# A change to a kernel

A Trainium2 kernel in raw Bass. Each change is traced through the code before it is run; then its result is given, and at the end why.

## The inputs

From the reference program:

~~~python
D_MODEL = 1024
BATCH = 1
SEQ = 1024
DEPTH = 1
DEC_BATCH = 8
DEC_SEQ = 1
PAST_LEN = 8192
PAGE_SIZE = 128
CHUNK = 128
A_WIDTH = D_MODEL
A_HEADS = 8
A_HEAD_DIM = A_WIDTH // A_HEADS
B_WIDTH = D_MODEL
B_GROUPS = 8
CONV_W = 3
FFN_HIDDEN = ((8 * D_MODEL // 3 + 255) // 256) * 256
EPS = 1e-6
IN_COLS = 2 * A_WIDTH + 3 * B_WIDTH + 2 * D_MODEL
SPLITS = (A_WIDTH, 2 * A_WIDTH, 2 * A_WIDTH + B_WIDTH, 2 * A_WIDTH + 2 * B_WIDTH,
          2 * A_WIDTH + 3 * B_WIDTH, 2 * A_WIDTH + 3 * B_WIDTH + D_MODEL)
kernel_name = "hybrid_sgu_shortconv_decoder_step"
_drawn_inputs = setup_inputs
def setup_inputs(seed: int = 0) -> dict:
    key = jax.random.key(seed)
    ks = jax.random.split(key, 24)
    f32 = jnp.float32
    nrm = lambda k, shape, s: (jax.random.normal(k, shape, f32) * s)
    gain = lambda k, shape: (1.0 + 0.05 * jax.random.normal(k, shape, f32))
    return {
        "x_prompt": nrm(ks[0], (BATCH, SEQ, D_MODEL), 1.0),
        "x_sample": nrm(ks[1], (DEC_BATCH, DEC_SEQ, D_MODEL), 1.0),
        "state_conv": nrm(ks[2], (DEPTH, DEC_BATCH, CONV_W - 1, B_WIDTH), 0.5),
        "mix_pre_g": gain(ks[3], (DEPTH, D_MODEL)),
        "mix_post_g": gain(ks[4], (DEPTH, D_MODEL)),
        "w_in": nrm(ks[5], (DEPTH, D_MODEL, IN_COLS), D_MODEL ** -0.5),
        "sgu_ln_g": gain(ks[6], (DEPTH, A_WIDTH)),
        "sgu_ln_b": nrm(ks[7], (DEPTH, A_WIDTH), 0.02),
        "w_s": nrm(ks[8], (DEPTH, A_HEADS, CHUNK, CHUNK), CHUNK ** -0.5),
        "b_s": 1.0 + nrm(ks[9], (DEPTH, A_HEADS, CHUNK), 0.1),
        "conv_w": nrm(ks[10], (DEPTH, CONV_W, B_WIDTH), CONV_W ** -0.5),
        "w_a_out": nrm(ks[11], (DEPTH, A_WIDTH, D_MODEL), A_WIDTH ** -0.5),
        "w_b_out": nrm(ks[12], (DEPTH, B_WIDTH, D_MODEL), B_WIDTH ** -0.5),
        "w_o": nrm(ks[13], (DEPTH, D_MODEL, D_MODEL), D_MODEL ** -0.5),
        "ffn_pre_g": gain(ks[14], (DEPTH, D_MODEL)),
        "ffn_post_g": gain(ks[15], (DEPTH, D_MODEL)),
        "w_gate": nrm(ks[16], (DEPTH, D_MODEL, FFN_HIDDEN), D_MODEL ** -0.5),
        "w_up": nrm(ks[17], (DEPTH, D_MODEL, FFN_HIDDEN), D_MODEL ** -0.5),
        "w_down": nrm(ks[18], (DEPTH, FFN_HIDDEN, D_MODEL), FFN_HIDDEN ** -0.5),
    }
def setup_inputs(seed=0):
    import zlib
    import numpy as np
    out = dict(_drawn_inputs(seed))
    spreads = {}
    factors = {'sgu_ln_b': 2.875}
    for name, (base, spread) in spreads.items():
        noise = np.random.default_rng([zlib.crc32(name.encode()), seed]).standard_normal(out[name].shape)
        drawn = base * np.exp(spread * noise) if base else spread * noise
        out[name] = __import__('jax').numpy.asarray(drawn.astype(out[name].dtype))
    for name, factor in factors.items():
        out[name] = (out[name] * factor).astype(out[name].dtype)
    return out
~~~

## The kernel

This version passes the check below. Parts that the changes do not touch are left out, as marked.

~~~python
from contextlib import ExitStack
import numpy as np
import concourse.bass as bass
from concourse import mybir
D = 1024
SEQ = 1024
NS = 8
KT = D // 128
FFN = 2816
EPS = 1e-6
CS = 258
CP = 260
# ... lines 13 to 19 left out
SLOT_A = [7, 5, 6, 0, 4, 1, 2, 3]
# ... lines 21 to 43 left out
for r, (b, _) in enumerate(RUNS):
# ... lines 45 to 61 left out
def used(b, pos):
# ... lines 63 to 65 left out
    return done(run, max(i for i, n in enumerate(QORDER[b]) if n // 2 == pos // 2))
# ... lines 67 to 76 left out
    return used(b - 1, places(b - 1).index(place))
def lo_at(b, pos):
    return HI_AT[b] + 1 + (pos if b in QORDER else LO_ORDER.index(pos))
def kps(b):
    n = max(b - B_D, 0) // MP
    return K_FIRST[n + 1] - K_FIRST[n] if b >= B_D else MP
def ht_set(j):
    return (1, 0)[j] if j < 2 else j
def slots_of(b):
    return SLOTS_A if b < B_B else SLOTS_B
def quarter_slot(b, q):
    return SLOT_A[q] if b < B_B else q + 4
T_HI = (5, 4, 6, 0, 7, 1, 2, 3)
V_TILES = [8, 0, 1, 2, 3, 4, 5, 6, 7]
HT_ORDER = (0, 2, 1, 3)
# ... lines 92 to 97 stand in the diff
P_OUT, P_CONV, P_LN = 0, KT, 4 * KT
P_ROWS = 5 * KT
def build(nc, x_prompt, x_sample, state_conv, mix_pre_g, mix_post_g, w_in, sgu_ln_g, sgu_ln_b, w_s,
          b_s, conv_w, w_a_out, w_b_out, w_o, ffn_pre_g, ffn_post_g, w_gate, w_up, w_down,
          y_prompt, y_sample, conv_prompt, conv_sample, v_sample):
    f32, f32r, i32 = mybir.dt.float32, mybir.dt.float32r, mybir.dt.int32
    ALU, ACT = mybir.AluOpType, mybir.ActivationFunctionType
    MUL, ADD, SUB = ALU.mult, ALU.add, ALU.subtract
    AX = mybir.AxisListType.X
    x1_dram = nc.dram_tensor("x1_dram", [9, 128, D], f32, kind="Internal").ap()
    ob_dram = nc.dram_tensor("ob_dram", [4, 128, 2, MP, CS], f32, kind="Internal").ap()
    ra_dram = nc.dram_tensor("ra_dram", [MP, 128, 4, 2, CS], f32, kind="Internal").ap()
    rb_dram = nc.dram_tensor("rb_dram", [MP, 128, 4, 2, CS], f32, kind="Internal").ap()
    hid_dram = nc.dram_tensor("hid_dram", [4, 3, 128, 2, MP, CS], f32, kind="Internal").ap()
    ht_dram = nc.dram_tensor("ht_dram", [4, 3, 128, 2, MP, CS], f32, kind="Internal").ap()
    ctx = ExitStack()
    with ctx:
        def sem(name):
            return ctx.enter_context(nc.semaphore(name))
        place = [(nc.sbuf_base + 31) // 32 * 32]
        def at(name, offset, shape, dt=f32):
            return nc.alloc_sbuf_tensor_at(name, shape, dt, offset=offset)
# ... lines 120 to 128 left out
        sa_at = take(2080)
# ... lines 130 to 149 left out
        post_gain, on_rows = q[:, :, 0, 0:256], q[:, :, 1, 0:256]
        pre2_gain = at("pre2_gain", ring_at + 6 * 2048, [128, 8, 512])[:, 0::7]
        x1n_rows = at("x1n_rows", sb_at, [128, D])
        s_a = at("s_a", sa_at, [128, 2, CS])
        s_bc = at("s_bc", sb_at, [128, 2, 2, CS])
        s_b, s_c = s_bc[:, 0], s_bc[:, 1]
        x_rows = [at(f"x_rows{n}", ring_at + 4096 * n, [128, D]) for n in range(2)]
        x_norm = [at(f"x_norm{n}", ring_at + 4096 * (2 + n), [128, D]) for n in range(2)]
        pre_gain = at("pre_gain", ring_at + 4096 * 4, [128, D])
        ws_rows = at("ws_rows", ring_at + 4096 * 5, [128, D])
        hist_rows = at("hist_rows", ring_at + 4096 * 6, [128, D])
        ln_g = at("ln_g", stage_at[1], [128, D])
        ln_b = at("ln_b", stage_at[1] + 4096, [128, D])
        v_smp = at("v_smp", q_at, [128, D])
        ws_t = at("ws_t", q_at + 4 * CS * 4, [128, D])
# ... lines 165 to 170 stand in the diff
        ident = at("ident", take(512), [128, 128])
        ones = at("ones", take(512), [128, 128])
        par = at("par", take(P_ROWS * 4), [128, P_ROWS])
        hist_at = take(512)
        hist = at("hist", hist_at, [128, KT, 2, NS])
        f_smp = at("f_smp", hist_at, [128, KT, NS])
        sum_smp = at("sum_smp", hist_at + 256, [128, NS])
        tail_at = take(320)
        tail = at("tail", tail_at, [128, 2 + NS, KT])
        small = at("small", take(192), [128, 48])
        assert place[0] <= nc.sbuf_usable_end, (place[0], nc.sbuf_usable_end)
        eps, warm = small[:, 46:47], small[:, 47:48]
        ps = ctx.enter_context(nc.psum_tensor("ps", [128, 8, 512], f32))
        def reg(r, gs):
            return ps[:, 2 * r + gs.start:2 * r + gs.stop, 0:CS]
        def slot(s, part, gs=both, kp=slice(0, MP)):
            return tp[:, s, part, gs, kp, 0:CS]
        def slot_f(s, part, gs=both, kp=slice(0, MP)):
            return tp_f[s][:, part, gs, kp, 0:CS]
        def slot_v(s, part, gs=both, kp=slice(0, MP)):
            return slot(s, part, gs, kp).bitcast(f32)
        def bank_pair(b, n=128):
            return ps[:, b:b + 2, :].rearrange("p a (k c) -> p (a k) c", c=128)[:, :, 0:n]
        def quarter(n, k_odd, m_odd):
            return stage[n][:, k_odd::2, 128 * m_odd:128 * m_odd + 128]
        def piece(s, part, gg):
            return tp_f[s][:, part, gg].rearrange("p k c -> p (k c)")[:, 0:D]
        def ring(t, b, pos, kp=MP):
            return t[:, places(b)[pos], 0:128 * kp].rearrange("p (k c) -> p k c", c=128)
        def home(t):
            tb = t // 2
            return tb % 2, tb // 2, 128 * (t % 2)
# ... lines 203 to 207 left out
        y_rows = [piece(5, u // 2, u % 2) for u in range(4)] + [t[:, :] for t in x1_late] \
            + [piece(6, part, 0) for part in range(2)] + [piece(7, 0, 0)]
# ... lines 210 to 230 left out
        w_o_hi, w_o_lo, w_o_raw = [None] * KT, [None] * KT, [None] * KT
        stage_r = at("stage_r", stage_at[0], [128, 2, D], f32r)
        stage_f = at("stage_f", stage_at[0], [128, 2, D])
        w_o_hi[0], w_o_lo[0], w_o_raw[0] = stage_r[:, 0, :], stage_r[:, 1, :], stage_f[:, 1, :]
        for m, p in O_RING.items():
            w_o_hi[m], w_o_lo[m], w_o_raw[m] = (t[:, p:p + 2, :].rearrange("p a c -> p (a c)") for t in (ring_hi, ring_lo, ring_f))
        for m, s in O_SLOT.items():
            w_o_hi[m], w_o_lo[m], w_o_raw[m] = (t.rearrange("p k c -> p (k c)")[:, 0:D]
                                                for t in (tp[:, s, 0, 1], tp[:, s, 1, 1], tp_f[s][:, 1, 1]))
        def w_ring(b, pos, kp=MP):
            if b != B_F:
                hi, lo = ring_hi[:, places(b)[pos]], ring_lo[:, places(b)[pos]]
            else:
                hi, lo = (tp[:, 2 + pos // 2, part, 0].rearrange("p k c -> p (k c)")[:, 512 * (pos % 2):512 * (pos % 2) + 512]
                          for part in range(2))
# ... lines 246 to 300 left out
        h_hi, h_lo = sem("h_hi"), sem("h_lo")
        o_in = [sem(f"o_in{m}") for m in range(KT)]
        o_hi, o_lo = sem("o_hi"), sem("o_lo")
        o_full, o_sq, o_scaled, o_packed = sem("o_full"), sem("o_sq"), sem("o_scaled"), sem("o_packed")
# ... lines 305 to 316 left out
        def rows_of(t):
            return 128 if t < 8 else NS
        @block.tensor
        def _(pe):
            def three(outs, w_h, w_l, x_h, x_l, first, last):
                ins = None
                for n, (w, x) in enumerate(((w_h, x_h), (w_h, x_l), (w_l, x_h))):
                    for o, xc in zip(outs, x):
                        ins = pe.matmul(o, w, xc, start=first and n == 0, stop=last and n == 2)
                return ins
            def turn_norm(i):
                rows = rows_of(V_TILES[i])
# ... lines 329 to 331 left out
                for k in range(KT):
                    at_k = k ^ 1 if i else k
                    ins = pe.transpose(ps[:, xn_bank(i) + k // 4, 128 * (at_k % 4):128 * (at_k % 4) + rows],
                                       x_norm[i % 2][0:rows, 128 * k:128 * k + 128], ident[0:rows, 0:rows])
                ins.then_inc(norm_turned, 1)
            def v_tile(i):
# ... lines 338 to 341 left out
                for k in range(KT):
# ... lines 343 to 346 left out
                    if t == 8:
                        x_h, x_l = smp_hi[:, k, :], smp_lo[:, k, :]
                    else:
                        b, gg, off = home(t)
                        x_h, x_l = (tp[:, SLOT_A[2 * (k % 2) + b], part, gg, k // 2, off:off + 128] for part in range(2))
                    outs = [ps[0:rows_of(t), 2 * (i % 2) + n, :] for n in range(2)]
                    w_h, w_l = ([w[:, k, 512 * n:512 * n + 512] for n in range(2)] for w in (wv_hi_t, wv_lo_t))
                    ins = three(outs, x_h, x_l, w_h, w_l, k == 0, k == KT - 1)
                ins.then_inc(v_full, 1)
            def turn_consts():
# ... lines 357 to 360 left out
                pe.transpose(ps[:, 4, 0:P_ROWS], par_rows[:, :], ident[0:P_ROWS, 0:P_ROWS])
                for k in range(KT):
                    pe.transpose(ps[:, 4, 128 + 16 * k:144 + 16 * k], hist_rows[0:2 * NS, 128 * k:128 * k + 128],
                                 ident[0:2 * NS, 0:2 * NS])
                for k in range(KT):
                    pe.transpose(ps[:, 5, NS * k:NS * k + NS], v_smp[0:NS, 128 * k:128 * k + 128], ident[0:NS, 0:NS])
                for h in range(KT):
                    ins = pe.transpose(ps[:, 6 + h // 4, 128 * (h % 4):128 * (h % 4) + 128],
                                       ws_rows[:, 128 * h:128 * h + 128], ident[:, :])
                ins.then_inc(const_turned, 1)
            def turn_bias():
                pe.wait_ge(const_copied, 3)
                pe.wait_ge(ln_in, 32)
                for h in range(KT):
                    ins = pe.matmul(ps[:, 4 + h // 4, 128 * (h % 4):128 * (h % 4) + 128], ln_b[:, 128 * h:128 * h + 128],
                                    ws_t[:, 128 * h:128 * h + 128], start=True, stop=True)
                ins.then_inc(bias_turned, 1)
            def turn_ident(times):
                for _ in range(times):
                    pe.transpose(ps[:, 0, 0:128], ident[:, :], ident[:, :])
# ... lines 381 to 389 left out
            def mix(m, r):
                for n in range(8):
                    ins = pe.matmul(ps[:, 2 * r + n // 4, 128 * (n % 4):128 * (n % 4) + 128],
                                    gv[:, n, 128 * m:128 * m + 128], ws_t[:, 128 * m:128 * m + 128], start=True, stop=True)
                ins.then_inc(mixed, 1)
            def half(r, i, pair, ready=None):
                b, gs = RUNS[r]
                n = QORDER[b][i]
                outs = [ps[:, 2 * pair + c, 0:CS] for c in range(gs.start, gs.stop)]
                for a in range(2):
                    pos = 2 * (n // 2) + a
                    pe.wait_ge(w_lo, lo_at(b, pos))
                    if ready:
                        pe.wait_ge(*ready(2 * a + n % 2))
                    w_h, w_l = w_ring(b, pos)
                    s = quarter_slot(b, 2 * a + n % 2)
                    for kp in range(kps(b)):
                        ins = three(outs, w_h[:, kp], w_l[:, kp],
                                    *([tp[:, s, part, c, kp, 0:CS] for c in range(gs.start, gs.stop)] for part in range(2)),
# ... lines 409 to 419 left out
            def product(r, p):
# ... lines 421 to 424 left out
                elif p == 5:
                    pe.wait_ge(c11_done, SIDX[r])
                elif p == 6:
                    pe.wait_ge(u1_done, SIDX[r])
                elif RUNS[r - 1][0] != b:
                    bank_free(r - 1, PBANK[p])
                pair, s = PBANK[p], slots_of(b)[p]
                outs = [ps[:, 2 * pair + c, 0:CS] for c in range(gs.start, gs.stop)]
                w_h, w_l = w_ring(b, p)
                for kp in range(kps(b)):
                    ins = three(outs, w_h[:, kp], w_l[:, kp],
                                *([tp[:, s, part, n, kp, 0:CS] for n in range(gs.start, gs.stop)] for part in range(2)),
# ... lines 437 to 477 left out
            for r in range(B_C, B_A):
                for p in range(7):
# ... lines 480 to 482 left out
                    if r == B_RA + 1 and p == 5:
                        pe.wait_ge(tail_ready, KT)
                        pe.wait_ge(c22_done, SIDX[r])
                        pe.transpose(ps[0:(2 + NS) * KT, 2 * W, 0:128], tail[:, :, :].rearrange("p j m -> p (j m)"), ident[:, :]) \
                            .then_inc(tail_turned, 1)
            for i in range(4):
                bank_free(B_A - 1, PLAIN_BANK[i])
                half(B_A, i, PLAIN_BANK[i], lambda q: (a_lo, (2, 1, 3, 4)[q]))
            for r in range(B_A + 1, B_B):
                for p in range(7):
                    if r == B_A + 1 and p in (1, 3, 4, 6):
                        pe.wait_ge(tx_lo, (1, 3, 4, 6).index(p) + 5)
                    product(r, p)
            for r in range(B_B, B_F):
                for i in range(4):
                    bank_free(r - 1, PLAIN_BANK[i])
                    half(r, i, PLAIN_BANK[i], (lambda q: (b_lo, (3, 1, 4, 2)[q])) if r == B_B else None)
            def o_part(i, j, k):
                t, (a, kp) = O_TILES[i], (k % 2, k // 2)
                if i < 2:
# ... lines 503 to 516 stand in the diff
                rows = rows_of(O_TILES[i])
                pe.wait_ge(x1n_ready, i + 1)
                if i:
                    pe.wait_ge(x1n_kept, i)
                for k in range(KT):
                    ins = pe.transpose(ps[:, x1n_banks(i)[k // 4], 128 * (k % 4):128 * (k % 4) + rows],
                                       x1n_rows[0:rows, 128 * k:128 * k + 128], ident[0:rows, 0:rows])
                ins.then_inc(x1n_turned, 1)
            pe.wait_ge(h_lo, 12)
            for j, k in enumerate(O_LOADS):
                for i, pair in ((0, Z), (1, Y)):
                    if j == 0:
                        bank_free(B_F - 1, pair)
                    o_part(i, j, k)
            for i in range(2, 9):
# ... lines 532 to 546 stand in the diff
                if i == 0:
                    pe.wait_ge(o_scaled, 7)
                elif i == 1:
                    pe.wait_ge(x1n_kept, 8)
                else:
                    pe.wait_ge(o_scaled, 6 + i)
                half(r, i, PLAIN_BANK[i], lambda q: (f_lo, (3, 1, 4, 2)[q]))
            turn_x1n(8)
            for i in range(4):
                bank_free(r, PLAIN_BANK[i])
                half(r + 1, i, PLAIN_BANK[i])
            pe.wait_ge(x1n_kept, 9)
            for i in range(4):
                half(r + 2, i, PLAIN_BANK[i], lambda q: (f_lo, (7, 5, 8, 6)[q]))
            for i in range(4):
# ... lines 562 to 577 left out
            def y_total(gg):
                pe.wait_ge(y_added, (14, 18)[gg])
                for n in range(4 + gg):
                    b, _, cols = y_tile(4 * gg + min(n, 3))
                    ins = pe.matmul(ps[:, 6 + gg, n:n + 1], ysum(b)[:, gg, cols], ones[:, 0:1], start=True, stop=True)
                if gg:
                    pe.wait_ge(y_packed, 1)
                    ins = pe.matmul(ps[0:NS, 7, 4:5], sum_smp[:, :], ones[:, 0:1], start=True, stop=True)
                ins.then_inc(y_sum, 1)
            def turn_y(v, u):
# ... lines 588 to 598 left out
                for k in range(4):
                    ins = pe.transpose(ps[0:rows, y_bank(v), 128 * k:128 * k + 128], f_of(4 * half + k), ident[:, :])
# ... lines 601 to 609 left out
            for n, u in enumerate(Y_ORDER):
# ... lines 611 to 617 left out
        def _(sp):
            def x_load(i):
# ... lines 620 to 623 left out
                sp.dma_start(x_rows[i % 2][0:rows_of(t), :], src).then_inc(x_in[i % 2], 16)
# ... lines 625 to 628 left out
            def load(b):
                if b < B_C:
                    src = columns(w_in[0], COL_U + 256 * b)
                elif b < B_RA:
                    src = columns(w_in[0], (COL_C, COL_X, COL_B)[(b - B_C) % 3] + 256 * ((b - B_C) // 3))
                elif b < B_A:
                    src = columns(w_in[0], (COL_RA, COL_RB)[(b - B_RA) // MP] + 256 * (b % MP))
                elif b < B_F:
                    src = columns((w_a_out, w_b_out)[(b - B_A) // MP][0], 256 * (b % MP))
                elif b < B_D:
# ... lines 639 to 641 left out
                if b in RAW_SLOT:
                    sp.wait_ge(o_full, 5 if RAW_HALF[b] == 0 else 7)
# ... lines 644 to 646 left out
                if b == B_F + 2:
                    sp.wait_ge(o_full, 9)
                elif b == B_F + 3:
                    sp.wait_ge(x1n_ready, 9)
                    sp.wait_ge(x1_saved, 16 * 9)
                elif b >= 2:
# ... lines 653 to 691 left out
            for b in range(B_C + 1, B_RA):
                mp, kind = (b - B_C) // 3, (b - B_C) % 3
                if kind == 2:
                    for i, n in enumerate(SPILL):
# ... lines 696 to 701 left out
            def gate_load(b, parts=None):
                for i, n in enumerate(parts or (SPILL if B_A + 1 < b <= B_B else QORDER[b - 1])):
                    if b == B_A:
                        sp.wait_ge(q_saved[n], 16 * 3 * MP)
                    elif b - 1 in QORDER:
# ... lines 707 to 710 left out
            for b in range(B_RA, B_A):
                spill = (ra_dram, rb_dram)[(b - B_RA) // MP]
                for i, n in enumerate(SPILL):
# ... lines 714 to 720 left out
            for b in range(B_A, B_F):
# ... lines 722 to 726 left out
                if b == B_B - 1:
                    for i, n in enumerate((3, 0, 2)):
# ... lines 729 to 732 left out
            def o_load(m):
                if m == 0:
                    sp.wait_ge(w_lo, HI_AT[B_F - 1])
                elif m != 2:
                    sp.wait_ge(prod_done, done(B_F - 1, {1: 1, 3: 1, 4: 2, 5: 3, 6: 3, 7: 3}[m]))
                sp.dma_start(w_o_raw[m], w_o[0][128 * m:128 * m + 128, :]).then_inc(o_in[m], 16)
            def res_load(i):
                t = O_TILES[i]
# ... lines 741 to 746 left out
                sp.dma_start(res[i % 2][0:rows_of(t), :], src).then_inc(res_in[i % 2], 16)
            def x1_save(i):
                t = O_TILES[i]
                rows = rows_of(t)
# ... lines 751 to 769 left out
            for i, n in enumerate(QORDER[B_UP0]):
# ... lines 771 to 777 left out
            def spill_totals(j):
                k = max(k for k in range(3) if K_FIRST[k] <= j)
                for i, t in enumerate(HT_ORDER):
# ... lines 781 to 831 left out
            def x1_load(u):
                if u == SAMPLES:
                    dst, src = y_rows[u][0:NS, :], x1_dram[8, 0:NS, :]
                else:
                    b, gg, cols = y_tile(u)
                    dst, src = y_rows[u], x1_dram[2 * (2 * gg + b) + cols.start // 128]
                sp.dma_start(dst, src).then_inc(x1_in[u // 4], 16)
            def y_store(n, u, columns):
# ... lines 840 to 842 left out
                if u == SAMPLES:
                    dst, rows = y_sample[:, 0, columns], NS
                else:
                    b, gg, cols = y_tile(u)
                    first = 256 * (2 * gg + b) + cols.start
                    dst, rows = y_prompt[0, first:first + 128, columns], 128
                sp.dma_start(dst, y_rows[u][0:rows, columns]).then_inc(y_out, 16)
# ... lines 850 to 861 left out
            for n, u in enumerate(Y_ORDER[:-1]):
# ... lines 863 to 870 left out
        def _(pool):
# ... lines 872 to 877 left out
            for part, (smp, ready) in enumerate(((smp_hi, xn_hi_done), (smp_lo, xn_lo_done))):
                pool.wait_ge(ready, 1)
                for a in range(2):
                    for b in range(2):
                        src = smp[:, a::2, :].rearrange("p k (g b i) -> p g k b i", g=2, b=2)[:, :, :, b, :]
                        pool.tensor_copy(tp[:, SLOT_A[2 * a + b], part, :, :, 256:CS], src).then_inc(smp_spread, 1)
# ... lines 884 to 887 left out
            def rest(b, p):
                kp = kps(b)
                hi, lo = w_ring(b, p, kp)
                pool.wait_ge(w_hi, HI_AT[b] + p + 1)
                if b in QORDER or p in (0, 2, 6):
                    src = raw_part(b, p, kp)
                else:
                    src = ring(ring_f, b, p, kp)
                    pool.wait_ge(s_sum, SUM_BASE[b] + {1: 2, 3: 4, 4: 3, 5: 4}[p])
                pool.tensor_tensor(lo, src, hi.bitcast(f32), SUB).then_inc(w_lo, 1)
            def prepare(b):
                for p in range(4) if b in QORDER else LO_ORDER:
                    rest(b, p)
            for b in range(B_F):
                prepare(b)
# ... lines 903 to 913 stand in the diff
            def sum_square(e):
                if e not in FIRST_SQUARES:
                    m, b, gs = y_event(e)
                    n = squares_before(e)
                    pool.wait_ge(y_sq, e + 1)
                    if n:
                        pool.wait_ge(y_added, n)
                    total = ysum(b)[:, gs]
                    pool.tensor_tensor(total, total, ysq(n % 2)[:, gs], ADD).then_inc(y_added, 1)
            for b in range(B_F + 2, B_END):
                if b > B_D + 2 * MP:
                    e = 4 * (b - 1 - B_D - 2 * MP)
                    rest(b, 0)
                    rest(b, 2)
                    rest(b, 1)
# ... lines 929 to 945 left out
            for v in range(0, 18, 3):
# ... lines 947 to 951 left out
                pool.tensor_tensor(y, y, y_tmp[v // 3 % 2][0:rows, :], ADD).then_inc(y_pool, 1)
# ... lines 953 to 962 left out
        def xn_prompt(t, part):
            b, gg, off = home(t)
            return tp[:, 0:6:5, part, gg, :, off:off + 128] if b else tp[:, 6:8, part, gg, :, off:off + 128]
# ... lines 966 to 973 left out
        def _(act):
            act.wait_ge(consts, 3)
            act.activation(warm, eps, ACT.Gelu_apprx_tanh)
            def square(i):
                rows = rows_of(V_TILES[i])
# ... lines 979 to 986 left out
            def norm_split(i):
                act.wait_ge(norm_turned, i + 1)
                if i == 0:
                    act.activation(smp_hi[:, :, :], bank_pair(xn_bank(0), NS), ACT.Copy).then_inc(xn_hi_done, 1)
                else:
                    act.activation(xn_prompt(V_TILES[i], 0), turned(xn_bank(i)), ACT.Copy).then_inc(xn_hi_done, 1)
            def hi(b, p):
# ... lines 994 to 997 left out
                elif b in QORDER or p in (0, 2, 6):
# ... lines 999 to 1003 left out
                if b == B_UP0:
                    act.wait_ge(o_full, 9)
                    if p == 3:
                        act.wait_ge(x1n_ready, 9)
                elif b and b != B_F:
# ... lines 1009 to 1031 left out
            for i in range(9):
# ... lines 1033 to 1039 left out
                rows = rows_of(V_TILES[i])
                dst = gv[:, V_TILES[i], :] if i else v_smp[0:NS, :]
                act.activation(dst.rearrange("p (a n) -> p a n", a=2), ps[0:rows, 2 * (i % 2):2 * (i % 2) + 2, :],
# ... lines 1043 to 1055 left out
            def u_gelu(n, ready, r):
                act.wait_ge(ready, SIDX[r])
# ... lines 1058 to 1099 left out
            def gate(n, ready, r):
                act.wait_ge(ready, SIDX[r])
# ... lines 1102 to 1107 left out
            for r in range(B_RA, B_A):
# ... lines 1109 to 1128 left out
                if r == B_RA + 1:
                    act.wait_ge(tail_turned, 1)
                    act.wait_ge(b_ready, 4 * MP)
                    act.activation(tail_out[:, :], ps[0:(2 + NS) * KT, 2 * W, 0:128], ACT.Copy).then_inc(tail_copied, 1)
# ... lines 1133 to 1165 left out
            def h_split(mp, i):
# ... lines 1167 to 1169 left out
                act.activation(slot(n, 0, both, mp), g[:, 2 * mp + n // 2, n % 2], ACT.Copy).then_inc(h_hi, 1)
            def o_split(m):
                act.wait_ge(o_in[m], 16)
                act.activation(w_o_hi[m], w_o_raw[m], ACT.Copy).then_inc(o_hi, 1)
# ... lines 1174 to 1180 left out
                    prepare(b + 1, 2)
                    h_split(mp, 3)
                else:
                    o_split(0)
                    o_split(2)
                    for i in range(4):
                        h_split(mp, i)
                        if i:
                            o_split((1, 3, 4)[i - 1])
                    for m in (5, 6, 7):
                        o_split(m)
            def squares_home(i):
                t = O_TILES[i] if O_TILES[i] < 8 else O_TILES[8]
                b, gg, off = home(t)
                return g[0:rows_of(O_TILES[i]), :, b, gg, off:off + 128]
# ... lines 1196 to 1201 stand in the diff
                rows = rows_of(O_TILES[i])
                act.wait_ge(x1_done, i + 1)
                src = res[i % 2][0:rows, :].rearrange("p (k c) -> p k c", c=128)
                act.activation(squares_home(i), src, ACT.Square, accum_out=small[0:rows, 9 + i:10 + i]).then_inc(x1_sq, 1)
            def x1n_keep(i):
                t = O_TILES[i]
                act.wait_ge(x1n_turned, i + 1)
                first, second = x1n_banks(i)
                if t == 8:
                    rows = bank_pair(first, NS).rearrange("p k (g b i) -> p b g k i", g=2, b=2)
                    for b in range(2):
                        for gg in range(2):
                            ins = act.activation(g[:, :, b, gg, 256:CS], rows[:, b, gg], ACT.Copy)
                else:
                    b, gg, off = home(t)
                    dst = g[:, :, b, gg, off:off + 128]
                    if second == first + 1:
                        ins = act.activation(dst, bank_pair(first), ACT.Copy)
                    else:
                        for n, bank in enumerate((first, second)):
                            ins = act.activation(dst[:, 4 * n:4 * n + 4], ps[:, bank, :].rearrange("p (k c) -> p k c", c=128), ACT.Copy)
                ins.then_inc(x1n_kept, 1)
            def f_split(c):
                b, gg = O_CHUNKS[c]
                act.wait_ge(x1n_kept, (3, 5, 7, 9)[c])
                if gg:
                    act.wait_ge(o_full, 9)
                for a in range(2):
                    act.activation(tp[:, 4 + 2 * a + b, 0, gg, :, 0:CS], x1n_part(a, b, gg), ACT.Copy).then_inc(f_hi, 1)
            def silu_plain(r, i):
                n, gs = QORDER[B_F][i], RUNS[r][1]
                act.wait_ge(prod_done, done(r, i))
                act.activation(q[:, n, gs], reg(PLAIN_BANK[i], gs), ACT.Silu).then_inc(pl_act, 1)
            def ft_split(n):
                act.wait_ge(ft_sum, n + 1)
                act.activation(slot(n, 0), slot_f(n, 1), ACT.Copy).then_inc(ft_hi, 1)
            act.activation(warm, eps, ACT.Silu)
            act.wait_ge(h_lo, 16)
# ... lines 1240 to 1257 stand in the diff
            o_square(6)
            f_split(1)
            prepare(B_F)
            x1_square(6)
            x1n_keep(5)
            o_square(7)
            x1_square(7)
            x1n_keep(6)
            r = FIRST_RUN[B_F]
            o_square(8)
            x1n_keep(7)
            prepare(B_UP0, 0, 3)
            f_split(2)
            x1_square(8)
# ... lines 1272 to 1277 left out
            x1n_keep(8)
# ... lines 1279 to 1289 left out
            def silu(n, ready, r):
                act.wait_ge(ready, SIDX[r])
# ... lines 1292 to 1326 left out
            def sq_gain(e):
# ... lines 1328 to 1334 left out
                if e in FIRST_SQUARES:
                    dst = ysum(b)
                else:
                    dst = ysq(n % 2)
                    if n >= 2:
                        act.wait_ge(y_added, n - 1)
                act.activation(dst[:, gs], g[:, m, b, gs], ACT.Square).then_inc(y_sq, 1)
# ... lines 1342 to 1348 left out
            for b in range(B_D, B_END - 1):
                r, (kb, mp) = FIRST_RUN[b], divmod(b - B_D, MP)
                if mp == 0:
                    for i, s in enumerate((7, 1, 2, 3)):
# ... lines 1353 to 1355 left out
                        elif kb == 2:
# ... lines 1357 to 1359 left out
                        elif i == 2:
                            prepare(b + 1, 3, 5)
                    prepare(b + 1, 5)
                elif kb == 2:
# ... lines 1364 to 1373 left out
                elif mp == MP - 1:
# ... lines 1375 to 1384 left out
            def y_scale(v):
# ... lines 1386 to 1391 left out
                act.activation(y_tmp[v // 3 % 2][0:rows, :], ps[0:rows, y_bank(v), :], ACT.Copy, scale=y_scale_of(u)).then_inc(y_scaled, 1)
# ... lines 1393 to 1408 left out
        def _(dve):
            links = [0]
            def link(ins):
                links[0] += 1
                ins.then_inc(chain, 1)
                dve.wait_ge(chain, links[0])
            def rsqrt(y, a, t):
                link(dve.tensor_scalar(y.bitcast(i32), a.bitcast(i32), -0.5, float(0x5F3759DF), MUL, ADD))
                for _ in range(3):
                    link(dve.tensor_scalar(t, y, y, None, MUL))
                    link(dve.tensor_scalar(t, t, -0.5, a, MUL, MUL))
                    link(dve.tensor_scalar(y, t, 1.5, y, ADD, MUL))
            def scale_rows(i):
                rows = rows_of(V_TILES[i])
                a, y, w = (small[0:rows, 20 + n:21 + n] for n in range(3))
                dve.wait_ge(sumsq, i + 1)
                link(dve.tensor_scalar(a, small[0:rows, i:i + 1], 1.0 / D, EPS, MUL, ADD))
# ... lines 1426 to 1431 left out
            def xn_rest(i):
                dve.wait_ge(xn_hi_done, i + 1)
                if i == 0:
                    dve.tensor_tensor(smp_lo[:, :, :], bank_pair(xn_bank(0), NS), smp_hi[:, :, :].bitcast(f32), SUB).then_inc(xn_lo_done, 1)
# ... lines 1436 to 1438 left out
            def v_layer_norm(i):
                rows = rows_of(V_TILES[i])
# ... lines 1441 to 1443 left out
                link(dve.bn_stats(small[0:rows, 30:36], v[:, 512:1024]))
                link(dve.bn_aggr(small[0:rows, 36:38], small[0:rows, 24:36]))
                a, y, w = (small[0:rows, 40 + n:41 + n] for n in range(3))
                link(dve.tensor_scalar(a, small[0:rows, 37:38], EPS, None, ADD))
# ... lines 1448 to 1459 left out
            for i in range(9):
# ... lines 1461 to 1466 left out
                if i == 0:
                    dve.wait_ge(v_norm, 1)
                    dve.wait_ge(ln_in, 32)
                    link(dve.tensor_tensor(v_smp[0:NS, :], v_smp[0:NS, :], ln_g[0:NS, :], MUL))
                    dve.tensor_tensor(v_smp[0:NS, :], v_smp[0:NS, :], ln_b[0:NS, :], ADD).then_inc(vs_ready, 1)
                if i == 7:
                    dve.wait_ge(const_turned, 1)
                    dve.tensor_copy(par[:, :], ps[:, 4, 0:P_ROWS])
                    dve.tensor_copy(hist[:, :, :, :].rearrange("p k t b -> p (k t b)"), ps[:, 4, 128:256]).then_inc(const_copied, 1)
                    dve.wait_ge(mix_in, 32)
                    link(dve.tensor_tensor(mix_s[:, :, :], ps[:, 5, 0:NS * KT].rearrange("p (k b) -> p k b", k=KT),
                                           ws00[:, :].unsqueeze(2).to_broadcast((128, KT, NS)), MUL))
                    dve.tensor_tensor(mix_s[:, :, :], mix_s[:, :, :], mix_b[:, :, 0:1].to_broadcast((128, KT, NS)), ADD).then_inc(const_copied, 1)
            def tx_total(n):
                x_q0, x_q1, x_q2, x_q3, t1, t2, t3, t4 = SLOT_A
                q1, q3 = slot_f(t3, 1), slot_f(t3, 0)
                if n == 0:
                    dve.tensor_tensor(q1, slot_v(x_q1, 0), slot_v(x_q1, 1), ADD)
                    link(dve.tensor_tensor(q3, slot_v(x_q3, 0), slot_v(x_q3, 1), ADD))
                    link(dve.tensor_tensor(slot_f(t1, 1), q1, slot_v(x_q0, 0), SUB))
                    ins = dve.tensor_tensor(slot_f(t1, 1), slot_f(t1, 1), slot_v(x_q0, 1), SUB)
                elif n == 1:
                    dve.wait_ge(tx_sum, 1)
                    ins = dve.tensor_tensor(slot_f(t2, 1), q3, slot_f(t1, 1), SUB)
                elif n == 2:
                    ins = dve.tensor_tensor(slot_f(t3, 1), q3, q1, SUB)
                else:
                    dve.wait_ge(tx_sum, 2)
                    link(dve.tensor_tensor(slot_f(t4, 1), slot_v(x_q2, 0), slot_f(t2, 1), SUB))
                    ins = dve.tensor_tensor(slot_f(t4, 1), slot_f(t4, 1), slot_v(x_q2, 1), ADD)
# ... lines 1497 to 1501 left out
            def sums(b, i):
# ... lines 1503 to 1509 left out
                if i == 0:
                    ins = dve.tensor_tensor(out, a21, a22, ADD)
                elif i == 1:
                    dve.wait_ge(s_sum, SUM_BASE[b] + 1)
                    ins = dve.tensor_tensor(out, ring(ring_f, b, 1, kp), a11, SUB)
                elif i == 2:
                    ins = dve.tensor_tensor(out, a11, a21, SUB)
                else:
                    dve.wait_ge(s_sum, SUM_BASE[b] + 2)
                    ins = dve.tensor_tensor(out, a12, ring(ring_f, b, 3, kp), SUB)
                ins.then_inc(s_sum, 1)
            def c11(r, dst):
# ... lines 1522 to 1524 left out
                dve.tensor_tensor(dst, reg(Y, gs), s_a[:, gs], ADD).then_inc(c11_done, 1)
            def u1(r):
# ... lines 1527 to 1529 left out
                dve.tensor_tensor(s_a[:, gs], reg(X, gs), s_a[:, gs], ADD).then_inc(u1_done, 1)
            def u3(r, dst):
                gs = RUNS[r][1]
                dve.wait_ge(u1_done, SIDX[r])
                dve.tensor_tensor(dst, reg(W, gs), s_a[:, gs], ADD).then_inc(u3_done, 1)
            def u2(r):
# ... lines 1536 to 1538 left out
                dve.tensor_tensor(s_a[:, gs], reg(Z, gs), s_a[:, gs], ADD).then_inc(u2_done, 1)
            def c22(r, dst):
                gs = RUNS[r][1]
                dve.wait_ge(u2_done, SIDX[r])
                dve.tensor_tensor(dst, reg(W, gs), s_a[:, gs], ADD).then_inc(c22_done, 1)
            def c12(r, dst):
# ... lines 1545 to 1547 left out
                dve.tensor_tensor(dst, reg(Y, gs), dst, ADD).then_inc(c12_done, 1)
            def c21(r, dst):
                gs = RUNS[r][1]
                dve.wait_ge(prod_done, done(r, 6))
                dve.tensor_tensor(dst, reg(X, gs), s_a[:, gs], ADD).then_inc(c21_done, 1)
            def mix_evict(m, r):
                heads = gv[:, :, 128 * m:128 * m + 128]
                dve.wait_ge(mixed, m + 1)
                dve.scalar_tensor_tensor(heads, bank_pair(2 * r), par[:, P_LN + m:P_LN + m + 1],
                                         mix_b[:, m:m + 1, :].to_broadcast((128, 8, 128)), MUL, ADD).then_inc(mix_out, 1)
            def u_product(m, b, src):
                smp = mix_s[:, m].rearrange("p (g b i) -> p b g i", g=2, b=2)[:, b]
                dve.wait_ge(mix_out, m + 1)
                dve.tensor_tensor(smp, smp, src[:, :, 256:CS], MUL)
                for gg in range(2):
                    heads = gv[:, 4 * gg + 2 * b:4 * gg + 2 * b + 2, 128 * m:128 * m + 128]
                    ins = dve.tensor_tensor(heads, heads, src[:, gg, 0:256].rearrange("p (h d) -> p h d", h=2), MUL)
# ... lines 1565 to 1573 left out
            dve.tensor_tensor(mix_b[:, :, :], mix_b[:, :, :], bank_pair(4), ADD).then_inc(bias_ready, 1)
# ... lines 1575 to 1628 left out
            def middle(r, nb, dst):
                u1(r)
                u3(r, dst)
# ... lines 1632 to 1645 left out
            def cx_product(m, a, b, x, n):
                smp = tail[:, 2:2 + NS, m].rearrange("p (g b i) -> p b g i", g=2, b=2)[:, b]
                rows = c_in[:, a, 2:2 + SEQ].rearrange("p (g b t) -> p b g t", g=2, b=2)[:, b]
                dve.tensor_tensor(smp, x[:, :, 256:CS], q[:, n, :, 256:CS], MUL)
                return dve.tensor_tensor(rows, x[:, :, 0:256], q[:, n, :, 0:256], MUL)
            def conv(mp, a, taps):
# ... lines 1652 to 1657 left out
                smp = [s.rearrange("p (g b i) -> p g b i", g=2, b=2) for s in (hist[:, m, 0, :], hist[:, m, 1, :], tail[:, 2:2 + NS, m])]
                for k in taps:
                    tap = par[:, P_CONV + KT * k + m:P_CONV + KT * k + m + 1]
                    rows = c_in[:, a, k:k + SEQ].rearrange("p (g b t) -> p g b t", g=2, b=2)
                    if k:
                        dve.wait_ge(conv_step, 3 * m + k)
                        for gg in range(2):
                            dve.scalar_tensor_tensor(out_s[:, gg], smp[k][:, gg], tap, out_s[:, gg], MUL, ADD)
                            ins = dve.scalar_tensor_tensor(out[:, gg], rows[:, gg], tap, out[:, gg], MUL, ADD)
                    else:
                        dve.tensor_scalar(out_s, smp[k], tap, None, MUL)
# ... lines 1669 to 1720 left out
            link(dve.memset(c_in[:, :, 0:2], 0.0))
# ... lines 1722 to 1748 left out
            for n, r in enumerate(range(B_RA, B_A)):
# ... lines 1750 to 1779 left out
            def a_gate(r, n, src, ready):
                mp = r - B_A
                dve.wait_ge(ready, SIDX[r])
# ... lines 1783 to 1804 left out
            for r in range(B_A + 1, B_B):
# ... lines 1806 to 1832 left out
                elif last:
                    b_rest(3)
            dve.wait_ge(a_gated, 4 * (MP - 1))
            def h_rest(step):
                mp, i = divmod(step, 4)
                n = QORDER[B_B][i]
                dve.wait_ge(h_hi, step + 1)
                dve.tensor_tensor(slot(n, 1, both, mp), g[:, 2 * mp + n // 2, n % 2], slot_v(n, 0, both, mp), SUB).then_inc(h_lo, 1)
            for mp, r in enumerate(range(B_B, B_F)):
                for i, n in enumerate(QORDER[r]):
                    step, part, tmp = 4 * mp + i, g[:, 2 * mp + n // 2, n % 2], (s_b, s_c)[i % 2]
# ... lines 1844 to 1849 left out
                    dve.tensor_tensor(part, part, tmp, ADD).then_inc(h_ready, 1)
# ... lines 1851 to 1853 left out
            def o_root(i, col, ready):
                rows = rows_of(O_TILES[i])
                a, y, w = (small[0:rows, 20 + n:21 + n] for n in range(3))
                dve.wait_ge(ready, i + 1)
                link(dve.tensor_scalar(a, small[0:rows, col:col + 1], 1.0 / D, EPS, MUL, ADD))
                rsqrt(y, a, w)
                return y
            def x1(i):
                rows = rows_of(O_TILES[i])
                o_rows = ps[0:rows, O_BANK[i]:O_BANK[i] + 2, :].rearrange("p a (n c) -> p (a n) c", n=2)
# ... lines 1864 to 1869 left out
                dve.wait_ge(res_in[i % 2], 16 * (i // 2 + 1))
                dve.tensor_tensor(sums, sums, on_rows[0:rows], ADD).then_inc(x1_done, 1)
            def x1_norm(i):
                rows = rows_of(O_TILES[i])
                dst, src = (t[0:rows, :].rearrange("p (n c) -> p n c", n=2) for t in (x1n_rows, res[i % 2]))
                y = o_root(i, 9 + i, x1_sq)
                if i == 0:
                    dve.wait_ge(pre2_in, 16)
                else:
                    dve.wait_ge(x1n_turned, i)
                dve.scalar_tensor_tensor(dst, src, y, pre2_gain[0:rows], MUL, MUL).then_inc(x1n_ready, 1)
            def f_rest(c):
                b, gg = O_CHUNKS[c]
                for a in range(2):
                    s = 4 + 2 * a + b
# ... lines 1885 to 1893 stand in the diff
                    f_rest(1)
            def up_plain(r, i):
                n, gs = QORDER[B_UP0][i], RUNS[r][1]
                dve.wait_ge(prod_done, done(r, i))
                dve.wait_ge(pl_act, PL_ACT[r - 1] + i + 1)
                dve.tensor_tensor(q[:, n, gs], reg(PLAIN_BANK[i], gs), q[:, n, gs], MUL).then_inc(pl_dve, 1)
            def ft_total(n):
                dve.wait_ge(x1n_kept, 9)
                if n == 0:
                    ins = dve.tensor_tensor(slot_f(0, 1), x1n_both(0, 1), x1n_both(0, 0), SUB)
                elif n == 1:
                    dve.wait_ge(ft_sum, 1)
                    ins = dve.tensor_tensor(slot_f(1, 1), x1n_both(1, 1), slot_f(0, 1), SUB)
                elif n == 2:
                    dve.wait_ge(prod_done, done(LAST_RUN[B_F], 3))
                    ins = dve.tensor_tensor(slot_f(2, 1), x1n_both(1, 1), x1n_both(0, 1), SUB)
                else:
                    dve.wait_ge(ft_sum, 2)
                    ins = dve.tensor_tensor(slot_f(3, 1), x1n_both(1, 0), slot_f(1, 1), SUB)
# ... lines 1913 to 1951 left out
            for j in range(1, J):
# ... lines 1953 to 1971 left out
                def hidden(n, i, ready):
                    dve.wait_ge(silu_ready, 4 * (j - 1) + 1 + i)
                    dve.wait_ge(ready, SIDX[r + 1])
# ... lines 1975 to 2010 left out
            def down_add(r, i):
# ... lines 2012 to 2015 left out
                part = g[:, n // 2, n % 2]
                dve.wait_ge(prod_done, done(r, i))
                dve.tensor_tensor(part, part, reg(PLAIN_BANK[i], both), ADD).then_inc(pl_dve, 1)
# ... lines 2019 to 2033 left out
            def gather(m, b, src, gs, ready):
                dve.tensor_tensor(g[:, m, b, gs], g[:, m, b, gs], src[:, gs], ADD).then_inc(ready, 1)
            def down_rest(r, ready, count, n=None):
# ... lines 2037 to 2042 left out
                if count:
                    dve.wait_ge(ready, count)
                c11(r, s_b[:, gs])
                dve.wait_ge(c11_done, SIDX[r])
                gather(m, 0, s_b, gs, ready)
# ... lines 2048 to 2053 left out
                dve.wait_ge(ready, count + 1)
# ... lines 2055 to 2059 left out
                gather(m + 1, 1, s_b, gs, ready)
# ... lines 2061 to 2065 left out
                gather(m, 1, s_c, gs, ready)
                dve.wait_ge(ready, count + 2)
                c21(r, s_b[:, gs])
                dve.wait_ge(c21_done, SIDX[r])
                gather(m + 1, 0, s_b, gs, ready)
            def y_root_of(n):
                base, sq, inv_y, tmp = y_small(n)
                total = ps[:, 6 + n, 0:4 + n]
                dve.wait_ge(y_sum, n + 1)
                dve.tensor_scalar(base, total, 1.0 / D, EPS, MUL, ADD).then_inc(y_base, 1)
                dve.wait_ge(y_root, n + 1)
                link(dve.reciprocal(inv_y, sq))
                link(dve.tensor_tensor(tmp, inv_y, inv_y, MUL))
                link(dve.scalar_tensor_tensor(tmp, tmp, -0.5, base, MUL, MUL))
                dve.scalar_tensor_tensor(inv_y, tmp, 1.5, inv_y, ADD, MUL).then_inc(y_rooted, 1)
                dve.wait_ge(y_rooted, n + 1)
            def y_unit(v):
# ... lines 2083 to 2087 left out
                dve.scalar_tensor_tensor(y, ps[0:rows, y_bank(v), :], y_scale_of(u), y, MUL, ADD).then_inc(y_done, 1)
# ... lines 2089 to 2143 left out
~~~

## The check

Each version is built for the chip and then run in the instruction-level simulator with its race detector on. The run must end, and the outputs must be finite and agree with the reference within bounds. A version can fail by a data race, a semaphore race, a deadlock, NaN or inf, wrong values, a read of memory that it has not written, or a refusal by the build. The simulator fills memory that was never written with NaN and refuses most reads of bytes that still belong to an earlier tile.

## Change 1, to the kernel above

~~~diff
--- before.py
+++ after.py
@@ -92,6 +92,7 @@
 O_CHUNKS = [(1, 0), (0, 0), (1, 1), (0, 1)]
 O_LOADS = [0, 2, 1, 3, 4, 5, 6, 7]
 O_TILES = [2, 3, 8, 0, 1, 6, 7, 4, 5]
+O_TURNS = {(3, 2): 0, (4, 1): 1, (5, 1): 2, (5, 6): 3, (6, 5): 4, (7, 5): 5, (8, 5): 6}
 O_BANK = [4, 2, 0] * 3
 O_SLOT = {1: 5, 3: 7, 5: 4, 7: 6}
 O_RING = {2: 4, 4: 0, 6: 2}
@@ -165,6 +166,7 @@
         mix_b = at("mix_b", sb_at, [128, KT, 128])
         smp_hi = at("smp_hi", sa_at, [128, KT, NS], f32r)
         smp_lo = at("smp_lo", sa_at + 256, [128, KT, NS], f32r)
+        smp_o, smp_zero = (at(name, sa_at, [128, KT, 32 + NS], dt) for name, dt in (("smp_o", f32r), ("smp_zero", f32)))
         par_rows = at("par_rows", sa_at + 512, [P_ROWS, 128])
         ws00 = at("ws00", sa_at + 1024, [128, KT])
         tail_out = s_bc[0:(2 + NS) * KT, 1].rearrange("p a c -> p (a c)")[:, 0:128]
@@ -503,14 +505,17 @@
                     pe.wait_ge(o_lo, j + 1)
                     if kp == MP - 1:
                         pe.wait_ge(h_lo, 13 + a)
+                w_h, w_l = ([w[:, 512 * n:512 * n + 512] for n in range(2)] for w in (w_o_hi[k], w_o_lo[k]))
                 if t == 8:
-                    x_h, x_l = smp_hi[:, k, :], smp_lo[:, k, :]
+                    for n in range(2):
+                        pe.matmul(ps[0:32 + NS, O_BANK[i] + n, :], smp_o[:, k, :], w_h[n], start=j == 0, stop=j == KT - 1)
+                    for n in range(2):
+                        ins = pe.matmul(ps[0:NS, O_BANK[i] + n, :], smp_o[:, k, 0:NS], w_l[n], start=False, stop=j == KT - 1)
                 else:
                     b, gg, off = home(t)
                     x_h, x_l = (tp[:, 2 * a + b, part, gg, kp, off:off + 128] for part in range(2))
-                outs = [ps[0:rows_of(t), O_BANK[i] + n, :] for n in range(2)]
-                w_h, w_l = ([w[:, 512 * n:512 * n + 512] for n in range(2)] for w in (w_o_hi[k], w_o_lo[k]))
-                ins = three(outs, x_h, x_l, w_h, w_l, j == 0, j == KT - 1)
+                    outs = [ps[:, O_BANK[i] + n, :] for n in range(2)]
+                    ins = three(outs, x_h, x_l, w_h, w_l, j == 0, j == KT - 1)
                 if j == KT - 1:
                     ins.then_inc(o_full, 1)
             def turn_x1n(i):
@@ -532,15 +537,15 @@
                 if i == 2:
                     bank_free(B_F - 1, X)
                     bank_free(B_F - 1, W)
-                    pe.wait_ge(o_packed, 8)
+                    pe.wait_ge(o_packed, 9)
                 elif i == 3:
                     pe.wait_ge(h_lo, 16)
                 if i >= 3:
                     pe.wait_ge(o_scaled, i - 2)
                 for j, k in enumerate(O_LOADS):
                     o_part(i, j, k)
-                    if j == (KT - 1 if i == 2 else KT - 3):
-                        turn_x1n(i - 2)
+                    if (i, j) in O_TURNS:
+                        turn_x1n(O_TURNS[i, j])
             turn_x1n(7)
             r = FIRST_RUN[B_F]
             for i in range(4):
@@ -903,11 +908,13 @@
             for i, m in enumerate(O_LOADS):
                 pool.wait_ge(o_hi, i + 1)
                 pool.tensor_tensor(w_o_lo[m], w_o_raw[m], w_o_hi[m].bitcast(f32), SUB).then_inc(o_lo, 1)
-            for part, (smp, ready) in enumerate(((smp_hi, h_hi), (smp_lo, h_lo))):
+            pool.wait_ge(h_hi, 16)
+            pool.memset(smp_zero[:, :, NS:32], 0.0).then_inc(o_packed, 1)
+            for part, ready in enumerate((h_hi, h_lo)):
                 pool.wait_ge(ready, 16)
                 for a in range(2):
                     for b in range(2):
-                        dst = smp[:, a::2, :].rearrange("p k (g b i) -> p g k b i", g=2, b=2)[:, :, :, b, :]
+                        dst = smp_o[:, a::2, 32 * part:32 * part + NS].rearrange("p k (g b i) -> p g k b i", g=2, b=2)[:, :, :, b, :]
                         pool.tensor_copy(dst, tp[:, 2 * a + b, part, :, :, 256:CS]).then_inc(o_packed, 1)
             prepare(B_F)
             prepare(B_UP0)
@@ -1196,6 +1203,8 @@
             def o_square(i):
                 rows = rows_of(O_TILES[i])
                 act.wait_ge(o_full, i + 1)
+                if rows == NS:
+                    act.wait_ge(o_packed, 10)
                 src = ps[0:rows, O_BANK[i]:O_BANK[i] + 2, :].rearrange("p a (k c) -> p (a k) c", c=128)
                 act.activation(squares_home(i), src, ACT.Square, accum_out=small[0:rows, i:i + 1]).then_inc(o_sq, 1)
             def x1_square(i):
@@ -1240,18 +1249,18 @@
             o_square(0)
             o_square(1)
             x1_square(0)
-            o_square(2)
             x1n_keep(0)
             x1_square(1)
+            o_square(2)
+            o_square(3)
             x1n_keep(1)
-            o_square(3)
             x1_square(2)
+            o_square(4)
+            x1_square(3)
             x1n_keep(2)
-            x1_square(3)
-            o_square(4)
             f_split(0)
+            x1n_keep(3)
             x1_square(4)
-            x1n_keep(3)
             o_square(5)
             x1_square(5)
             x1n_keep(4)
@@ -1885,9 +1894,18 @@
                     dve.wait_ge(f_hi, 2 * c + a + 1)
                     dve.tensor_tensor(tp[:, s, 1, gg, :, 0:CS], x1n_part(a, b, gg), tp[:, s, 0, gg, :, 0:CS].bitcast(f32), SUB) \
                         .then_inc(f_lo, 1)
+            def o_fold(i):
+                b, gg, off = home(O_TILES[7])
+                low = g[0:NS, :, b, gg, off:off + 128]
+                whole, part = (ps[p:p + NS, O_BANK[i]:O_BANK[i] + 2, :].rearrange("p a (k c) -> p (a k) c", c=128) for p in (0, 32))
+                dve.wait_ge(o_full, i + 1)
+                link(dve.tensor_copy(low, part))
+                dve.tensor_tensor(whole, whole, low, ADD).then_inc(o_packed, 1)
             for i in range(9):
                 x1(i)
-                if i == 5:
+                if i == 1:
+                    o_fold(2)
+                elif i == 5:
                     f_rest(0)
                 x1_norm(i)
                 if i == 7:
~~~

### Trace

1. The diff, hunk by hunk.
 - `O_TURNS` maps (tile step, load step) to the index of an x1n transpose.
 - `smp_o` (f32r) and `smp_zero` (f32) alias `sa_at`, shape [128, 8, 40].
 - `o_part` for t == 8 becomes a 40-column matmul plus an 8-column one. Other tiles write `ps[:, ...]`.
 - The PE wait on `o_packed` goes from 8 to 9, and the turns follow `O_TURNS`.
 - Pool gains a memset, and its copies go to `smp_o`.
 - `o_square` waits `o_packed` 10 for the sample tile.
 - The ACT sequence is reordered.
 - DVE gains `o_fold(2)` between `x1(1)` and `x1_norm(1)`.

2. Space and aliases. One `smp_o` row is 8·40·4 = 1280 bytes, and `sa_at = take(2080)`, so it fits. The overlapping names are `s_a` (2064 bytes), `smp_hi`, `smp_lo`, `par_rows` and `ws00`. Could an old reader still be using bytes 512 to 1279? `par_rows`, `ws00` and the early `smp_hi`/`smp_lo` uses belong to the opening phase. `s_a` is used by DVE up to the B_A runs, before the 16 `h_ready` increments on the same engine. Pool runs `pool.wait_ge(h_hi, 16)` before the memset, and the sixteenth `h_split` follows those DVE steps. A later `s_a` write comes after `x1(2)`, whose root waits `o_sq` 3, which needs `o_full` 3. Both ends are ordered.

3. Are all 40 columns written before PE reads them? For each k, the memset fills columns 8..31. Part 0 fills 0..7 and part 1 fills 32..39. For part 1, a = 0, b = 1, the view is `smp_o[:, 0::2, 32:40]` split (2, 2, 2), with destination shape [128, 2, 4, 2]. The source `tp[:, 1, 1, :, :, 256:258]` has the same shape. The four (a, b) pairs cover every k and column. The memset is fp32 zero, whose bits are also zero as f32r. Nothing is left unwritten.

4. Semaphore counts. Pool gives 1 + 2·4 = 9, and PE waits 9. Could DVE's `o_fold` increment stand in for a Pool one? It runs only after `dve.wait_ge(o_full, 3)`, and `o_full` 3 comes from tile i = 2, issued after the PE wait on 9. DVE's increment is therefore always the tenth. ACT waits 10, which needs all of them. No ambiguity.

5. The matmuls for i = 2, banks 0 and 1. At j = 0, `start=True` on `ps[0:40]` clears both quadrants (⌈40/32⌉·32 = 64 partitions) in each bank and overwrites. Rows 0..7 hold hi·w_h, 8..31 zero, 32..39 lo·w_h. Then hi·w_l goes to rows 0..7 with `start=False`; its bits are set, so it adds. At j = 3 both add. At j = 7 the first matmul carries stop and the second still adds to rows 0..7. Does a stop break that addition? The Trainium skill's PSUM page says `last_mm` behaves like plain accumulation, with bits set until the next `first_mm`. The sum of rows 0..7 and 32..39 gives the old three products. `ins` is the last matmul, and matmuls complete in program order, so `o_full` 3 covers both banks.

6. `o_fold(2)` operands. `O_TILES[7]` is 4; `home(4)` gives b = 0, gg = 1, off = 0. `low` is `g[0:8, :, 0, 1, 0:128]`, shape [8, 8, 128]. `part` is `ps[32:40, 0:2, :]` viewed as [8, 8, 128], and `whole` matches. The copy reads PSUM at quadrant 1 and writes SBUF at quadrant 0; each is one start address, and for such a copy, with one input, the vector engine page's model treats differing start quadrants only as a hold. The add has one PSUM input, one SBUF input and a 4-byte PSUM output, which the PSUM rules permit. `link` makes the second instruction wait for the copy through `chain`.

7. Does `low` collide in `g`? The last g readers before it are `h_split` and `h_rest`. Pool's copies waited `h_hi` 16 and `h_lo` 16 before `o_packed` 9, which precedes `o_full` 3. Squares of tile 8 use `home(5)`, off 128, a different range. The next writer of `home(4)` is ACT's `o_square(7)`, after `o_square(2)`, which waited for the fold's increment. The sample columns 256:258 lie outside `low`. Ordered on both sides.

8. PSUM banks 0 and 1 after the fold. ACT `o_square(2)` waits 10, and `x1(2)` reads after `o_sq` 3. PE's next write there is i = 5, after `pe.wait_ge(o_scaled, 3)`. Meanwhile i = 3 writes banks 4, 5 and i = 4 writes 2, 3, each after its `o_scaled`. The body of `x1n_banks` is left out; each transpose waits for the previous keep, and turns 0 to 3 move only later, while 4 to 6 stay.

9. Can the new order lock? The first trips:
 - PE finishes i = 2 without any turn, so `o_full` 3 arrives.
 - ACT gives `o_sq` 1, 2 and `x1_sq` 1; DVE gives `o_scaled` 1, `x1n_ready` 1, `o_scaled` 2, then the fold.
 - PE i = 3 passes `o_scaled` 1, turns 0 at j = 2, and finishes `o_full` 4.
 - ACT keeps 0, then `x1_square(1)`, then `o_square(2)`. DVE `x1_norm(1)` has `x1_sq` 2 and turned 1, giving ready 2, then `x1(2)`.
 - PE i = 4, j = 1 turns 1 (ready 2, kept 1). ACT `o_square(3)` has `o_full` 4, keeps 1, and `x1_square(2)` has `x1_done` 3.

10. A middle trip. DVE gives ready 3, then `x1(3)` on `o_sq` 4. ACT `o_square(4)` needs `o_full` 5, which PE gives after turn 1 alone. PE i = 5 has `o_scaled` 3, turns 2 (ready 3, kept 2). ACT `x1_square(3)` has `x1_done` 4, so ready 4 follows; `x1n_keep(2)` gives kept 3. At j = 6 turn 3 has ready 4 and kept 3. `f_split(0)` needs kept 3, `x1n_keep(3)` needs turned 4. `x1(4)` has `o_sq` 5, so `x1_square(4)` has `x1_done` 5; PE ends i = 5 with `o_full` 6, releasing `o_square(5)`.

11. The last trips. PE i = 6 turns 4 on ready 5, kept 4; i = 7 turns 5 on ready 6, kept 5; i = 8 turns 6 on ready 7, kept 6. ACT's matching keeps, and squares 6, 7 and 8, sit in the unchanged tail. `f_rest(0)` at DVE step 5 has `f_hi` from `f_split(0)`, issued before `x1_square(4)`. `f_split(0)` still follows `o_square(4)`, and its gg = 0 targets miss the weights held at gg = 1. No cycle appears.

12. Weighing. No step ended in a fault. The riskiest new access is the fold's in-place write of PSUM rows 0..7 beside ACT's square of them; `act.wait_ge(o_packed, 10)` closes it, and `o_scaled` 3 closes the bank's reuse. A small residue lies in how the check treats the 40-row group with its two stops. The forecast is a pass.

Verdict before the run: it passes the check (chance of passing: 83 in 100).

### Result

The version read memory that it had not written, or went out of bounds.

~~~text
RuntimeError: Attempt to read data for sbuf tensor smp_o_93 (id: 50) accessed memory that's potentially conflicting with
  - smp_zero_94 (line 120, 
~~~

## Trying a fix

The message, cut after "(line 120,", refuses a read through `smp_o_93` of bytes that belong to `smp_zero_94`; 50 is the id of `smp_o`. The change allocates `smp_o` and `smp_zero` at `sa_at`. For every k, `pool.memset(smp_zero[:, :, NS:32], 0.0)` gives columns 8 to 31 to `smp_zero`, while the copies write only 0 to 7 and 32 to 39 through `smp_o`. The matmul then reads `smp_o[:, k, :]`, all 40 columns. The wait on 9 orders this but leaves the 24 zero columns with the other tensor. Those zeros must be written through `smp_o`, as f32r. A Pool subtraction into f32r is already used for `w_o_lo`; subtracting `w_o_hi[0]` from itself keeps that form. Reading through `smp_zero` instead would leave the copied columns with the other tensor.

~~~diff
--- before.py
+++ after.py
@@ -167,5 +167,5 @@
         smp_hi = at("smp_hi", sa_at, [128, KT, NS], f32r)
         smp_lo = at("smp_lo", sa_at + 256, [128, KT, NS], f32r)
-        smp_o, smp_zero = (at(name, sa_at, [128, KT, 32 + NS], dt) for name, dt in (("smp_o", f32r), ("smp_zero", f32)))
+        smp_o = at("smp_o", sa_at, [128, KT, 32 + NS], f32r)
         par_rows = at("par_rows", sa_at + 512, [P_ROWS, 128])
         ws00 = at("ws00", sa_at + 1024, [128, KT])
@@ -910,5 +910,6 @@
                 pool.tensor_tensor(w_o_lo[m], w_o_raw[m], w_o_hi[m].bitcast(f32), SUB).then_inc(o_lo, 1)
             pool.wait_ge(h_hi, 16)
-            pool.memset(smp_zero[:, :, NS:32], 0.0).then_inc(o_packed, 1)
+            o_zero = w_o_hi[0].rearrange("p (k c) -> p k c", c=128)[:, :, NS:32].bitcast(f32)
+            pool.tensor_tensor(smp_o[:, :, NS:32], o_zero, o_zero, SUB).then_inc(o_packed, 1)
             for part, ready in enumerate((h_hi, h_lo)):
                 pool.wait_ge(ready, 16)
~~~

All 40 columns now have `smp_o` as their writer. The source view is [128, 8, 24], like the destination; its weights are finite, and Pool has already waited for `o_hi` 8. The increment remains, so Pool still gives nine and the fold the tenth; PE's wait on 9 covers the subtraction. No space is added. The remaining risk is a fault hidden behind the read, such as the later accumulation after a partial stop or the fold's PSUM access. Chance of passing: 80 in 100.

The patched version stopped with an error in the simulator.

~~~text
RuntimeError: I-6958: start=False matmul into ps outside an open accumulation group in that PSUM bank (none started, already stopped, or the data belongs to another group): missing start=True?
~~~

### A second try, on top of the first

The refused read of `smp_o` is gone, so the first cause held; a fault that it hid now shows. I-6958 refuses a `start=False` matmul into `ps` outside an open group and lists three possible reasons without choosing. The change's sample branch supplies one: at j = 7 the 40-column matmul in each bank has `stop=j == KT - 1`, then the 8-column one adds with `start=False`. `three` stopped only its last matmul. Step 5 took the chip's flag rule as enough; the check also tracks the group. Exactly the last matmul per bank must stop it, and its stop should cover rows 32 to 39 too. Giving both matmuls the same 40 rows supplies that, and also removes any mismatch of regions. Rows 32 to 39 then gain lo·w_l, which the fold adds.

~~~diff
--- before.py
+++ after.py
@@ -509,7 +509,7 @@
                 if t == 8:
                     for n in range(2):
-                        pe.matmul(ps[0:32 + NS, O_BANK[i] + n, :], smp_o[:, k, :], w_h[n], start=j == 0, stop=j == KT - 1)
+                        pe.matmul(ps[0:32 + NS, O_BANK[i] + n, :], smp_o[:, k, :], w_h[n], start=j == 0, stop=False)
                     for n in range(2):
-                        ins = pe.matmul(ps[0:NS, O_BANK[i] + n, :], smp_o[:, k, 0:NS], w_l[n], start=False, stop=j == KT - 1)
+                        ins = pe.matmul(ps[0:32 + NS, O_BANK[i] + n, :], smp_o[:, k, :], w_l[n], start=False, stop=j == KT - 1)
                 else:
                     b, gg, off = home(t)
~~~

Each bank now sees one start, fifteen additions over the same 40 rows and one stop on the last. The count of four matmuls per k and the `o_full` increment stay. The fold gives all four products, adding only the small lo·w_l term of the exact product, so the values should stay within bounds. What remains is the fold's write into PSUM and the reordered waits, which no run has reached yet. Chance of passing: 85 in 100.

The patched version passed the check.

The run confirms the two patches together in the simulator; the patched version was not run on a chip. They remove both refusals without adding a wait. Both patches only quiet the simulator's checks: by the code and the PSUM page, the version before them would give the right sums on a chip as well. The first try's "must be written through `smp_o`, as f32r" is firmer than the runs show: the refusal asks for the same tensor. The last patch changed the stop and the row range at once, so the run does not show which of the two was needed. It gives up the 8-column second matmul, and rows 32..39 gain lo·w_l. The fold and the new turn order passed only with everything else, so neither is proven alone.

## Why change 1 failed

The deciding rule of the first fault is the check's own: it "refuses most reads of bytes that still belong to an earlier tile", whatever their value. Before the change the sample tile was packed and read as `smp_hi` and `smp_lo`, with no gap to fill.

By the code only the checker objects there. A chip would read the right bytes, since zero has the same bits in f32 and f32r and `pe.wait_ge(o_packed, 9)` orders the memset before the matmuls. This was not run on a chip.

The second fault has its own rule: in the simulator, as the message puts it, a `start=False` matmul like this kernel's needs an open accumulation group in that PSUM bank. Before the change, `stop=last and n == 2` put the stop on the final matmul of each bank. By the PSUM page the early stop would not break the sum on a chip.

The trace in hindsight. Step 3 is true of the bytes but stopped short of the check's rule. It tested the bit pattern ("fp32 zero, whose bits are also zero as f32r") and closed with "Nothing is left unwritten". It treated equal addresses as equal ownership and never asked under which name the gap was written. Step 2 listed older aliases of `sa_at` but not this new pair. The printed kernel reads one tensor through another dtype without a second name: `hi.bitcast(f32)`.

Step 5 settled the add after `stop` with the PSUM page's account of `last_mm`. That answers for the chip only. Once the first fault was gone, the run ended in I-6958, and the patched version no longer has that order. The recounted numbers of steps 2, 4 and 6 (1280 bytes, 9 and 10 on `o_packed`, `home(4)`) hold. Step 12 named the two stops as a small residue but left the ownership of the gap out, so the 83 was too high on both counts.

To carry over. When a change lays two tensors on the same bytes, of one dtype or of two, check for every byte of each read that its latest writer used the same tensor name; a correct value and correct semaphore order do not satisfy the ownership check. When it splits an accumulation, put the stop on the last matmul of each bank, and let that stop cover all the rows of the group: the simulator may refuse an add that the chip would take.
